# A change to a kernel

A Trainium2 kernel in raw Bass for eight cores. Each change is traced through the code before it is run; then its result is given, and at the end why.

## The inputs

From the reference program:

~~~python
D_MODEL = 1024
BATCH = 1
SEQ = 1024
DEPTH = 1
HEAD_DIM = 64
N_HEADS_A = 8
N_HEADS_B = 8
N_KV_B = 2
GQA_GROUP = N_HEADS_B // N_KV_B
D_A = N_HEADS_A * HEAD_DIM
D_B = N_HEADS_B * HEAD_DIM
D_KV_B = N_KV_B * HEAD_DIM
D_MIX = D_A + D_B
SPLITS = (D_A, 2 * D_A, 3 * D_A, 4 * D_A, 4 * D_A + D_B, 4 * D_A + D_B + D_KV_B, 4 * D_A + D_B + 2 * D_KV_B)
D_IN = 4 * D_A + 2 * D_B + 2 * D_KV_B
DIL_PATTERNS = ((128, 1), (512, 4), (2048, 16))
BLOCK = 128
GRID_W = 64
ROPE_THETA = 10000.0
N_BUCKETS = 32
MAX_DISTANCE = 1024
PLE_DIM = 256
EPS = 1e-6
NEG_INF = -1e30
kernel_name = "hybrid_dilated_gqa2drope_encoder_layer"
_drawn_inputs = setup_inputs
def setup_inputs(seed: int = 0) -> dict:
    key = jax.random.key(seed)
    ks = jax.random.split(key, 13)
    f32 = jnp.float32
    x = jax.random.normal(ks[0], (BATCH, SEQ, D_MODEL), f32)
    p = jax.random.normal(ks[1], (DEPTH, BATCH, SEQ, PLE_DIM), f32)
    ln_g = 1.0 + 0.02 * jax.random.normal(ks[2], (DEPTH, D_MODEL), f32)
    w_in = jax.random.normal(ks[3], (DEPTH, D_MODEL, D_IN), f32) * D_MODEL ** -0.5
    qn_a = 1.0 + 0.02 * jax.random.normal(ks[4], (DEPTH, HEAD_DIM), f32)
    kn_a = 1.0 + 0.02 * jax.random.normal(ks[5], (DEPTH, HEAD_DIM), f32)
    qn_b = 1.0 + 0.02 * jax.random.normal(ks[6], (DEPTH, HEAD_DIM), f32)
    kn_b = 1.0 + 0.02 * jax.random.normal(ks[7], (DEPTH, HEAD_DIM), f32)
    w_out = jax.random.normal(ks[8], (DEPTH, D_MIX, D_MODEL), f32) * D_MIX ** -0.5
    w_ple = jax.random.normal(ks[9], (DEPTH, PLE_DIM, D_MODEL), f32) * PLE_DIM ** -0.5
    w_pgate = jax.random.normal(ks[10], (DEPTH, D_MODEL, D_MODEL), f32) * D_MODEL ** -0.5
    rel_bias = 0.5 * jax.random.normal(ks[11], (N_BUCKETS, N_HEADS_A), f32)
    return {"x": x, "p": p, "ln_g": ln_g, "w_in": w_in, "qn_a": qn_a, "kn_a": kn_a,
            "qn_b": qn_b, "kn_b": kn_b, "w_out": w_out, "w_ple": w_ple,
            "w_pgate": w_pgate, "rel_bias": rel_bias}
def setup_inputs(seed=0):
    import zlib
    import numpy as np
    out = dict(_drawn_inputs(seed))
    spreads = {}
    factors = {'ln_g': 8.0,
     'qn_a': 8.0,
     'kn_a': 8.0,
     'qn_b': 8.0,
     'kn_b': 8.0,
     'rel_bias': 2.916,
     'p': 3.567,
     'w_ple': 3.582,
     'w_pgate': 5.101}
    for name, (base, spread) in spreads.items():
        noise = np.random.default_rng([zlib.crc32(name.encode()), seed]).standard_normal(out[name].shape)
        drawn = base * np.exp(spread * noise) if base else spread * noise
        out[name] = __import__('jax').numpy.asarray(drawn.astype(out[name].dtype))
    for name, factor in factors.items():
        out[name] = (out[name] * factor).astype(out[name].dtype)
    return out
~~~

## The kernel

This version passes the check below. Parts that the changes do not touch are left out, as marked.

~~~python
import math
from contextlib import ExitStack
import concourse.bass as bass
import numpy as np
from concourse import mybir
F32 = mybir.dt.float32
F32R = mybir.dt.float32r
ACT = mybir.ActivationFunctionType
ALU = mybir.AluOpType
AX = mybir.AxisListType
CORES = 8
P = 128
SEQ = 1024
D_MODEL = 1024
KT = D_MODEL // P
MT = SEQ // P
HD = 64
NA = NB = 8
NKV = 2
# ... lines 20 to 26 left out
KEYS_A = 2 * OWN + (RES - 1) * WIN
TILES_A = -(-KEYS_A // P)
LAST_A = KEYS_A - (TILES_A - 1) * P
PAD_A = TILES_A * P
# ... lines 31 to 34 left out
LAST_M = TILES_A - 1
TILE_ORDER = (LAST_M,) + tuple(range(LAST_M))
assert OWN == P and KEYS_A == 688 and TILES_A == 6 and LAST_A <= HD
# ... lines 38 to 46 left out
SLICES = []
for k in range(KT + 1):
    if k < KT:
        SLICES += [("in", k, KA, 512, TILES_A * (k == KT - 1))]
# ... lines 51 to 53 left out
def kvb(k):
    return ("in", k, KVB, 256, MT // 2 * (k == KT - 1))
# ... lines 56 to 58 left out
for step in range(KT):
# ... lines 60 to 67 left out
S_VA = len(SLICES)
SLICES += [("in", k, VA, 512, TILES_A * (k == KT - 1)) for k in range(KT)]
V_LAST = 3
STEPS += [range(S_VA + k, S_VA + k + 1) for k in range(KT - V_LAST)]
S_OUT = len(SLICES)
# ... lines 73 to 82 left out
assert S_OUT > LO_RING and (LO_RING - HI_RING) % 2 == 0
LO_CELLS = LO_RING + PAIRS - RING_PAIRS
ACC1, ACC2, ACC3 = 0, 8, 14
ACC_OUT = 20
LATE = 30
def in_pair(n):
    return S_OUT - LO_RING + 2 * n + 1 if n < LO_ONLY else S_OUT - RING_PAIRS + n
def lo_cell(s):
    if s < S_OUT:
        return s % LO_RING
    n = (s - S_OUT) % PAIRS
    return in_pair(n) % LO_RING if n < RING_PAIRS else LO_RING + n - RING_PAIRS
def by_pool(s):
    return S_OUT <= s < S_OUT + PAIRS or SLICES[s][0] == "in" and SLICES[s][2] == KVB
EARLY = 10
SPLIT_AT = {1: 10, 2: 11, 3: 12, 4: 13, 5: 14, 6: 15, 7: 16, 9: 17, 10: 18, 11: 19, 12: 20}
assert sorted(SPLIT_AT.values()) == list(range(EARLY, PAIRS))
def split_count(s):
# ... lines 101 to 108 stand in the diff
def stream_pieces():
    pieces = [("x", 0, -KT, KT + 512), ("w", 0, KA, 512), ("x", 0, 512, 512)]
    for s in range(1, S_OUT):
        _, k, c0, n, _ = SLICES[s]
        if s < S_GATES and c0 == KA:
            pieces.append(("x", k, 0, SEQ))
        pieces.append(("w", s, c0, n))
    return pieces
def stream_place(what, index, c0):
    at = 0
# ... lines 119 to 122 left out
def hybrid_layer(nc, stream, x_rows, pT, w_out, w_ple, w_pgate, rel_bias,
                 gains_c, ident_c, onehot_c, mask_c, cs_c, out):
    ctx = ExitStack()
    with ctx:
        def alloc(stack, name, shape, dt=F32):
            return stack.enter_context(nc.sbuf_tensor(name, shape, dt))
        def sem(name):
            return ctx.enter_context(nc.semaphore(name))
# ... lines 131 to 138 left out
        QBH = alloc(ctx, "QB_high", [P, NKV, NB // 2, P], F32R)
        QBL = alloc(ctx, "QB_low", [P, NKV, NB // 2, P], F32R)
        gates = alloc(ctx, "gates", [P, D_MODEL])
        x_n2 = alloc(ctx, "x_rows2", [P, D_MODEL])
        small = alloc(ctx, "small", [P, 256])
# ... lines 144 to 153 left out
        with ExitStack() as st:
            KTB = alloc(st, "KTB", [P, NKV, SEQ], F32R)
# ... lines 156 to 162 left out
        with ExitStack() as st:
            VB = alloc(st, "VB", [P, MT, NKV, 2 * HD], F32R)
# ... lines 165 to 175 left out
        with ExitStack() as st:
            alloc(st, "raw_0", [P, 8, 512])
            rawKB = alloc(st, "rawKB", [P, MT, NKV, HD])
# ... lines 179 to 181 left out
        with ExitStack() as st:
            VAT = alloc(st, "VA", [P, TILES_A, NA, 2 * HD], F32R)
        alloc(ctx, "place4", [P, TILES_A * NA * 2 * HD])
# ... lines 185 to 193 left out
        with ExitStack() as st:
            tab_k = alloc(st, "tab_k", [P, 4, MT, HD // 2])
# ... lines 196 to 199 left out
        cs = alloc(ctx, "cos_sin", [P, 2, MT, HD // 2])
# ... lines 201 to 203 left out
            hT = alloc(st, "hT", [P, KT, 2 * SEQ + HD], F32R)
        with ExitStack() as st:
            yT = alloc(st, "yT", [P, 2, KT, P], F32R)
            PT = alloc(st, "PT", [P, 2, MT, 2, P], F32R)
            U = alloc(st, "U", [P, BIASES, KEYS_A])
            ynat = alloc(st, "ynat", [P, D_MODEL])
            ysum = alloc(st, "y_sum", [P, 2, 4 * HD])
            with ExitStack() as inner:
                late_ht_in = alloc(inner, "late_ht_loaded", [P, HT_PAIRS, 2, 512])
            late_ht = alloc(st, "late_ht", [P, HT_PAIRS, 2, 512], F32R)
# ... lines 214 to 219 stand in the diff
        rstd = small[:, 26:26 + MT + 1]
        ones = small[:, 35:36]
        negmax = small[:, 40:56]
        den = small[:, 56:72]
        rden = small[:, 72:88]
        ss = small[:, 96:160].rearrange("p (i h) -> p i h", h=8)
        ssk = small[:, 160:176].rearrange("p (m h) -> p m h", h=NKV)
        relb = small[0:N_BUCKETS, 176:184]
        ps = ctx.enter_context(nc.psum_tensor("ps", [P, 8, 512], F32))
        gain_set = sem("gain_set")
        ident_in = sem("ident_in")
        warm_set = sem("warm_set")
        bias_in = sem("bias_in")
        tables_in = sem("tables_in")
        x_in = [sem(f"x_in{k}") for k in range(KT)]
        xn_in = [sem(f"xn_in{i}") for i in range(ROW_BUFFERS)]
        xn_sq = sem("xn_sq")
        x_first = [sem(f"x_first{i}") for i in range(2)]
        relb_split, onehot_set = sem("relb_split"), sem("onehot_set")
        x_hi, x_lo = sem("x_hi"), sem("x_lo")
        w_in_s = [sem(f"w_in_s{i}") for i in range(LO_CELLS)]
        w_hi, w_lo_pool, w_lo_dve = sem("w_hi"), sem("w_lo_pool"), sem("w_lo_dve")
        w_used, acc_ready = sem("w_used"), sem("acc_ready")
        strip_mm, strip_add, strip_out = sem("strip_mm"), sem("strip_add"), sem("strip_out")
        u_in = [sem(f"u_in{i}") for i in range(BIASES)]
        dve, pool = sem("dve"), sem("pool")
        ones_set = sem("ones_set")
        stat_sum = sem("stat_sum")
        x_root, rstd_ready = sem("x_root"), sem("rstd_ready")
        raw_act, raw_dve = sem("raw_act"), sem("raw_dve")
        item_sq, item_red, item_root, item_norm = sem("item_sq"), sem("item_red"), sem("item_root"), sem("item_norm")
# ... lines 251 to 257 stand in the diff
        s_ready, max_done, exp_done = sem("s_ready"), sem("max_done"), sem("exp_done")
        t_ready, pt_hi, pv_done = sem("t_ready"), sem("pt_hi"), sem("pv_done")
        pt_lo = sem("pt_lo")
        den_inv, gate_div, y_read, y_done = sem("den_inv"), sem("gate_div"), sem("y_read"), sem("y_done")
        yt_ready, yt_hi, yt_lo = sem("yt_ready"), sem("yt_hi"), sem("yt_lo")
        own_in, p_in, p_split = sem("own_in"), sem("p_in"), sem("p_split")
        xn_add, xn_t, xn_hi, xn_lo = sem("xn_add"), sem("xn_t"), sem("xn_hi"), sem("xn_lo")
        gate_ready = sem("gate_ready")
        sig_done, out_calc, out_dma = sem("sig_done"), sem("out_calc"), sem("out_dma")
# ... lines 267 to 273 left out
        def high(s):
            n, w = (s - S_OUT) % PAIRS, SLICES[s][3]
            if s < S_OUT:
# ... lines 277 to 282 left out
        def low(s):
            n, w = (s - S_OUT) % PAIRS, SLICES[s][3]
            if s < S_OUT or n < RING_PAIRS:
                return lo_ring[:, lo_cell(s), 0:w]
            return (late_ht, late_kb, late_vb)[late_place(n)][:, n - (IN_HT, IN_KB, IN_VB)[late_place(n)], 1, 0:w]
        def loaded(s):
            n, w = (s - S_OUT) % PAIRS, SLICES[s][3]
            if s < S_OUT or n < RING_PAIRS:
                return lo_ring_in[:, lo_cell(s), 0:w]
            return (late_ht_in, late_kb_in, late_vb_in)[late_place(n)][:, n - (IN_HT, IN_KB, IN_VB)[late_place(n)], 1, 0:w]
        def wait_used(eng, s):
            if SLICES[s][4]:
                eng.wait_ge(acc_ready, sum(q[4] for q in SLICES[:s + 1]))
# ... lines 296 to 299 left out
        def high_free(eng, s):
            if HI_RING <= s < S_OUT:
                wait_used(eng, s - HI_RING)
        def low_free(eng, s):
            n = s - S_OUT
# ... lines 305 to 309 left out
            elif n < IN_KB:
                eng.wait_ge(acc_ready, ACC_OUT)
# ... lines 312 to 321 left out
        def strip_bank(b):
            return ps[0:NA, 7 - b % 2, :]
        def item_bank(j):
            return ps[:, 7 - j % 2, :]
        def item_rows(i):
            return slice(0, HD if i == LAST_M else P)
        def stat_of(m):
            return slice(MT, MT + 1) if m == LAST_M else slice(m, m + 1)
        def item_sum_at(step):
            return SUM_STEP.index(step) if step in SUM_STEP else None
        def item_at(step):
            return ITEM_STEPS.index(step) if step in ITEM_STEPS else None
        def by_act(slices):
            return [s for s in slices if not by_pool(s)]
        def slices_of(step):
            if step < KT - 3:
                return by_act(STEPS[step + 2])
# ... lines 339 to 345 stand in the diff
            if i < TILES_A:
                n = P if i != TILES_A - 1 else LAST_A
                return [(bank[ROWS[g], :].rearrange("p (j n) -> p j n", n=P)[:, :, 0:n],
                         KTA[ROWS[g], g, :, i * P:i * P + n]) for g in range(2)]
            if i < 8:
                high = QAH if i == 6 else QBH
                return [(bank[ROWS[g], :].rearrange("p (j n) -> p j n", n=P), high[ROWS[r], g])
                        for g in range(2) for r in (g, 1 - g)]
            return [(bank[ROWS[g], :], KTB[ROWS[g], g, 512 * (i - 8):512 * (i - 8) + 512]) for g in range(NKV)]
        def item_lows(j):
            i = ITEM_ORDER[j]
            if i < TILES_A:
                return [(src, high, KTA[ROWS[1 - g], g, :, i * P:i * P + src.shape[2]])
                        for g, (src, high) in enumerate(item_highs(j))]
            if i < 8:
                low = QAL if i == 6 else QBL
                return [(src, high, low[ROWS[g], g]) for g, (src, high) in enumerate(item_highs(j)[::2])]
            return [(src, high, KTB[ROWS[1 - g], g, 512 * (i - 8):512 * (i - 8) + 512])
                    for g, (src, high) in enumerate(item_highs(j))]
# ... lines 365 to 371 left out
        def tiles_of(u):
            return TILES_A if u >= NB else MT
# ... lines 374 to 382 left out
        def s_banks(u):
            b = 6 if u % 2 == 0 else 0
            return ps[:, b:b + 2, :].rearrange("p b n -> p (b n)")
        def t_tiles(u, b):
            return range(4 * b, min(4 * b + 4, tiles_of(u)))
        def pt_place(u, b, part):
            n = len(t_tiles(u, b))
            return (ps[:, 2 + b, 0:n * P].rearrange("p (t q) -> p t q", q=P), PT[:, u % 2, 4 * b:4 * b + n, part, :])
        def y_bank(g):
            return ps[:, 4 + g % 2, :].rearrange("p (i d) -> p i d", d=2 * HD)
        def y_cols(g):
            c0 = D_MODEL // 2 + 256 * g if g < 2 else 256 * (g - 2)
            return slice(c0, c0 + 256)
        YT_PARTS = (((4, 5, 6, 7), 2), ((0, 1), 3), ((2, 3), 4))
        YT_BANKS = (6, 6, 1)
        OUT_BANKS = (7, 0)
        def yt_place(n, part):
# ... lines 400 to 406 stand in the diff
        def out_cols(n):
            c, c0, c1, _ = PARTS[n]
            return slice(512 * c + c0, 512 * c + c1)
        block = ctx.enter_context(nc.Block())
        @block.sync
        def _(sp):
            def piece(what, index, c0):
                at, n = stream_place(what, index, c0)
                return stream[at:at + P * n].rearrange("(p n) -> p n", n=n)
# ... lines 416 to 423 left out
            for s in range(S_GATES):
                _, k, c0, _, _ = SLICES[s]
                if s == 0:
# ... lines 427 to 431 left out
                    continue
# ... lines 433 to 437 left out
            for dst, src, arrived in constants:
                sp.dma_start(dst, src).then_inc(arrived, 16)
            for s in range(STEPS[1].stop, S_OUT + 2):
# ... lines 441 to 443 left out
            for s in range(S_OUT + 2, S_OUT + 8):
                load_slice(s)
            sp.wait_ge(kb_norm, 1)
# ... lines 447 to 457 left out
            for s in range(S_OUT + 8, S_OUT + IN_KB):
# ... lines 459 to 463 left out
            for s in range(S_OUT + IN_KB, S_OUT + IN_VB):
                load_slice(s)
            load_bias(BIASES)
            for s in range(S_OUT + IN_VB, S_OUT + PAIRS):
# ... lines 468 to 470 left out
            for s in range(S_OUT + PAIRS, NS):
                load_slice(s)
            for n in range(len(PARTS)):
                sp.wait_ge(out_calc, n + 1)
                sp.dma_start(out[:, out_cols(n)], ofin[:, out_cols(n)]).then_inc(out_dma, 16)
            sp.wait_ge(out_dma, 16 * len(PARTS))
        @block.gpsimd
        def _(gp):
            n = [0]
            def link(ins):
                n[0] += 1
                ins.then_inc(pool, 1)
                gp.wait_ge(pool, n[0])
            gp.memset(msx, 1.0)
            gp.memset(ones, 1.0).then_inc(ones_set, 1)
            def zero_pad(j):
                if j < 2:
                    gp.wait_ge(t_ready, 2 * (NB - 2 + j) + 2)
                gp.memset(probs[:, j * PAD_A + KEYS_A:(j + 1) * PAD_A], 0.0).then_inc(pad_zero, 1)
            def split_slice(s):
                slice_in(gp, s)
                high_free(gp, s)
                link(gp.tensor_copy(high(s), loaded(s)))
                gp.tensor_tensor(low(s), loaded(s), high(s).bitcast(F32), ALU.subtract).then_inc(w_lo_pool, 1)
            def divide_gate(g):
                gt = gates[:, y_cols(g)].rearrange("p (i d) -> p i d", d=HD)
                gp.wait_ge(den_inv, g + 1)
                gp.wait_ge(gate_silu, 1)
                gp.tensor_tensor(gt, gt, rden[:, 4 * g:4 * g + 4].unsqueeze(2).broadcast_to([P, 4, HD]), ALU.mult)\
                    .then_inc(gate_div, 1)
            def gate_heads(g):
                gp.wait_ge(y_read, g + 1)
                gp.wait_ge(gate_div, g + 1)
                gp.tensor_tensor(ynat[:, y_cols(g)], ysum[:, g % 2, :], gates[:, y_cols(g)], ALU.mult)\
                    .then_inc(y_done, 1)
            def split_p():
                gp.wait_ge(p_in, 16)
                link(gp.tensor_copy(pTr[:, 0], pTs[:, :, :]))
                gp.tensor_tensor(pTr[:, 1], pTs[:, :, :], pTr[:, 0].bitcast(F32), ALU.subtract).then_inc(p_split, 1)
            for s in range(S_GATES, S_VA):
                if s == STEPS[2].stop:
                    gp.wait_ge(bias_in, 48)
# ... lines 513 to 519 stand in the diff
                if u == NB - 1:
                    zero_pad(0)
                if u % 4 == 1 and u >= 5:
                    gate_heads(u // 4 - 1)
                if u == NB - 1:
                    zero_pad(1)
                if u % 4 == 3 and u < UNITS - 1:
                    divide_gate(u // 4)
                if u == 0:
                    zero_pad(2)
                if u == 8:
                    split_p()
                if u in SPLIT_AT:
                    split_slice(S_OUT + SPLIT_AT[u])
# ... lines 534 to 536 left out
        def _(act):
            def hi_slice(s):
                slice_in(act, s)
                high_free(act, s)
                act.activation(high(s), loaded(s), ACT.Copy).then_inc(w_hi, 1)
# ... lines 542 to 550 left out
            act.wait_ge(ones_set, 1)
            act.activation(small[:, 36:37], ones, ACT.Sqrt)
            for s in range(S_GATES):
                _, k, col, _, _ = SLICES[s]
                if s == 0:
                    for c in range(2):
                        c0, c1 = 512 * c, 512 * c + 512
                        act.wait_ge(x_first[c], 16)
                        act.activation(x_part(0, 0, c0, c1), x_raw(0, c0, c1), ACT.Copy, scale=x_raw(0, -KT, 1 - KT))\
# ... lines 560 to 562 left out
                    continue
                if col == KA:
                    act.wait_ge(gain_set, 1)
                    act.wait_ge(x_in[k], 16)
                    act.activation(x_part(0, k, 0, SEQ), x_raw(k, 0, SEQ), ACT.Copy, scale=gT[:, k:k + 1])\
# ... lines 568 to 576 left out
            for m in range(0, 8, 2):
                act.wait_ge(acc_ready, ACC1 + m + 1)
                act.activation(raw[:, m, :], ps[:, m, :], ACT.Copy).then_inc(raw_act, 1)
# ... lines 580 to 586 left out
            def item_rooted(j):
                i = ITEM_ORDER[j]
                rows = item_rows(i)
                act.wait_ge(item_red, j + 1)
                act.wait_ge(stat_sum, 3 if 4 <= i < TILES_A else 2 if 1 <= i < 4 else 1)
                act.activation(ss[rows, i, :], ss[rows, i, :], ACT.Sqrt,
                               bias=eps64[rows, stat_of(i if i < TILES_A else 0)]).then_inc(item_root, 1)
            def item_high(j):
                act.wait_ge(item_t, j + 1)
                if j == 8:
                    act.wait_ge(strip_out, 16)
                for src, dst in item_highs(j):
                    ins = act.activation(dst, src, ACT.Copy)
# ... lines 600 to 616 stand in the diff
                    act.activation(gates[:, 512 * c:512 * c + 512], ps[:, 4 + c, :], ACT.Copy,
                                   scale=rstd[:, 0:1]).then_inc(gate_done, 1)
            def kb_square():
                act.wait_ge(kb_raw, MT // 2)
                act.wait_ge(item_norm, ITEM_ORDER.index(7) + 1)
                act.activation(rope_tmp[:, :, :].rearrange("p t n -> p (t n)"),
                               rawKB[:, :, :, :].rearrange("p m h d -> p (m h d)"), ACT.Square).then_inc(kb_sq, 1)
            for step in range(2 * KT):
                if step < KT and item_sum_at(step - 1) is not None:
                    item_rooted(item_sum_at(step - 1))
                if step == 6:
# ... lines 628 to 639 stand in the diff
                    item_squares(item_sum_at(step + 1))
                for s in slices_of(step):
                    hi_slice(s)
                if item_at(step) is not None and step != KT - 1:
                    item_high(item_at(step))
                for m in SQUARES.get(step, ()):
                    square_rows(m)
                for m in SQUARES.get(step, ()):
                    if m + ROW_BUFFERS < MT:
                        load_rows(m + ROW_BUFFERS)
                if step == KT:
                    kb_square()
# ... lines 652 to 660 stand in the diff
                rows, src = slice(0, P), ps[:, m, :]
                if m == LAST_M:
                    act.activation(va_end[:, :], ps[HD:, m, :], ACT.Copy).then_inc(va_end_out, 1)
                    act.wait_ge(va_end_sum, 1)
                    rows, src = slice(0, HD), va_end[:, :]
                act.activation(VAT[rows, m, :, 0:HD], src.rearrange("p (h d) -> p h d", d=HD), ACT.Copy,
                               scale=rstd[rows, stat_of(m)]).then_inc(va_hi, 1)
            def exp(u):
                dilated = unit(u)[0]
                act.wait_ge(max_done, u + 1)
# ... lines 671 to 673 left out
                src = e if dilated else s_banks(u)
                act.activation(e, src, ACT.Exp, bias=negmax[:, u:u + 1], scale=-1.0, accum_out=den[:, u:u + 1])\
                    .then_inc(exp_done, 1)
            def pt_high(u, b):
                act.wait_ge(t_ready, 2 * u + b + 1)
                if u >= 2 and b == 0:
                    act.wait_ge(pv_done, u - 1)
                src, dst = pt_place(u, b, 0)
                act.activation(dst, src, ACT.Copy).then_inc(pt_hi, 1)
            def yt_high(n):
                act.wait_ge(yt_ready, n + 1)
# ... lines 685 to 691 stand in the diff
                    pt_high(0, 0)
                    pt_high(0, 1)
                va_high(m)
            for u in range(UNITS):
                if u == UNITS - 3:
                    yt_high(0)
                for b in range(2 if u else 0):
                    pt_high(u, b)
                if u + 2 < UNITS:
                    exp(u + 2)
            yt_high(1)
            for q in range(PAIRS, LATE):
                if q == PAIRS + 3:
                    yt_high(2)
                hi_slice(S_OUT + q)
            for c in range(2):
                act.wait_ge(xn_t, c + 1)
                act.activation(xnT[:, 0, 4 * c:4 * c + 4, :], ps[:, 2 + c, :].rearrange("p (j n) -> p j n", n=P),
                               ACT.Copy).then_inc(xn_hi, 1)
            for q in range(LATE, NS - S_OUT):
                hi_slice(S_OUT + q)
            for n in range(len(PARTS)):
# ... lines 714 to 716 left out
        def _(dv):
# ... lines 718 to 729 left out
            def tables():
# ... lines 731 to 734 left out
                for t, (tab, odd) in enumerate(((0, 0), (1, 1), (1, 0), (0, 1))):
                    dv.tensor_tensor(tab_q[:, t], cs[:, tab, 0], gains[:, 2, odd::2], ALU.mult)
                    ins = dv.tensor_tensor(tab_k[:, t], cs[:, tab],
                                           gains[:, 3, odd::2].unsqueeze(1).broadcast_to([P, MT, HD // 2]),
# ... lines 739 to 767 left out
            for m in range(1, 8, 2):
                dv.wait_ge(acc_ready, ACC1 + m + 1)
                if m == LAST_M:
                    link(dv.tensor_copy(raw[0:HD, m, :], ps[HD:, m, :]))
                    dv.tensor_tensor(raw[0:HD, m, :], ps[0:HD, m, :], raw[0:HD, m, :], ALU.add).then_inc(raw_dve, 1)
                elif m < 7:
                    dv.tensor_copy(raw[:, m, :], ps[:, m, :]).then_inc(raw_dve, 1)
                else:
                    dv.tensor_copy(raw[:, m, :].rearrange("p (j g d) -> p g j d", g=NKV, d=HD),
                                   ps[:, m, :].rearrange("p (g j d) -> p g j d", g=NKV, d=HD)).then_inc(raw_dve, 1)
# ... lines 778 to 784 left out
            def item_sums(j):
                i = ITEM_ORDER[j]
                dv.wait_ge(item_sq, j + 1)
                rows = item_rows(i)
                dv.tensor_reduce(ss[rows, i, :], sq[rows, j % 2, :].rearrange("p (h d) -> p h d", d=HD), AX.X, ALU.add)\
                    .then_inc(item_red, 1)
# ... lines 791 to 808 left out
            def item_low(j):
                dv.wait_ge(item_hi, j + 1)
                for src, high, dst in item_lows(j):
                    ins = dv.tensor_tensor(dst, src, high.bitcast(F32), ALU.subtract)
                ins.then_inc(item_lo, 1)
            def strip_sum(b):
                n0, n1 = 512 * b, min(512 * b + 512, STRIP)
                dv.wait_ge(strip_mm, b + 1)
                dv.tensor_tensor(strip_s[:, n0:n1], strip_bank(b)[:, 0:n1 - n0], strip_s[:, n0:n1], ALU.add)\
                    .then_inc(strip_add, 1)
            def row_stats(c0, c1):
                dv.wait_ge(xn_sq, min(c1, MT))
                if c1 > MT:
# ... lines 822 to 831 stand in the diff
            def dense_key_sums():
                dv.wait_ge(kb_sq, 1)
                kb2 = rope_tmp[:, :, :].rearrange("p t n -> p (t n)").rearrange("p (i d) -> p i d", d=HD)
                link(dv.tensor_reduce(ssk.rearrange("p m h -> p (m h)"), kb2, AX.X, ALU.add))
                dv.tensor_tensor(ssk, ssk, eps64[:, 0:MT].unsqueeze(2).broadcast_to([P, MT, NKV]), ALU.add)\
                    .then_inc(kb_sum, 1)
            def dense_keys():
                kb = rawKB[:, :, :, :].rearrange("p m h d -> p (m h) d")
                dv.wait_ge(kb_root, 1)
                link(dv.reciprocal(ssk, ssk))
                link(dv.tensor_tensor(kb, kb, ssk.rearrange("p m h -> p (m h)").unsqueeze(2)
                                      .broadcast_to([P, MT * NKV, HD]), ALU.mult))
                tmp = rope_tmp[:, :, :].rearrange("p t (m h d) -> p t m h d", h=NKV, d=HD // 2)
                rope(rawKB[:, :, :, 0::2], rawKB[:, :, :, 1::2],
                     lambda t: tab_k[:, t].unsqueeze(2).broadcast_to([P, MT, NKV, HD // 2]),
                     tmp[:, 0], tmp[:, 1]).then_inc(kb_norm, 1)
            for step in range(2 * KT):
                if step < KT and item_sum_at(step - 1) is not None:
# ... lines 850 to 879 stand in the diff
                    dense_key_sums()
                if step == KT + 1:
                    dense_keys()
            def va_low(i):
                m = TILE_ORDER[i]
                rows, src = slice(0, P), ps[:, m, :]
                if m == LAST_M:
                    dv.wait_ge(va_end_out, 1)
                    dv.tensor_tensor(va_end[:, :], ps[0:HD, m, :], va_end[:, :], ALU.add).then_inc(va_end_sum, 1)
                    rows, src = slice(0, HD), va_end[:, :]
                dv.wait_ge(va_hi, i + 1)
                dv.scalar_tensor_tensor(out=VAT[rows, m, :, HD:], in0=src.rearrange("p (h d) -> p h d", d=HD),
                                        scalar=rstd[rows, stat_of(m)], in1=VAT[rows, m, :, 0:HD].bitcast(F32),
                                        op0=ALU.mult, op1=ALU.subtract).then_inc(va_lo, 1)
            def largest(u):
# ... lines 895 to 903 left out
                dv.tensor_tensor_reduce(out=probs_of(u), in0=s_banks(u)[:, 0:KEYS_A], in1=bias,
                                        scale=1.0, scalar=3e38, op0=ALU.add, op1=ALU.min,
                                        accum_out=negmax[:, u:u + 1]).then_inc(max_done, 1)
            def pt_low(u, b):
                dv.wait_ge(pt_hi, 2 * u + b + 1)
                src, dst = pt_place(u, b, 1)
                dv.tensor_tensor(dst, src, pt_place(u, b, 0)[1].bitcast(F32), ALU.subtract).then_inc(pt_lo, 1)
# ... lines 911 to 920 left out
            def yt_low(i):
                dv.wait_ge(yt_hi, i + 1)
                src, dst = yt_place(i, 1)
                dv.tensor_tensor(dst, src, yt_place(i, 0)[1].bitcast(F32), ALU.subtract).then_inc(yt_lo, 1)
            for m in range(TILES_A):
# ... lines 926 to 929 left out
                if m == TILES_A - 1:
# ... lines 931 to 947 left out
            def add_x(c):
                cols = slice(512 * c, 512 * c + 512)
                dv.wait_ge(acc_ready, ACC_OUT + c + 1)
                if c == 0:
                    dv.wait_ge(own_in, 16)
                dv.tensor_tensor(xnew[:, cols], ps[:, OUT_BANKS[c], :], xo[:, cols], ALU.add).then_inc(xn_add, 1)
            def xn_low():
                for c in range(2):
                    dv.wait_ge(xn_hi, c + 1)
                    dv.tensor_tensor(xnT[:, 1, 4 * c:4 * c + 4, :], ps[:, 2 + c, :].rearrange("p (j n) -> p j n", n=P),
                                     xnT[:, 0, 4 * c:4 * c + 4, :].bitcast(F32), ALU.subtract).then_inc(xn_lo, 1)
            for q in range(PAIRS, NS - S_OUT):
# ... lines 960 to 967 left out
                lo_slice(S_OUT + q)
            for i, (c, c0, c1, _) in enumerate(PARTS):
                cols = out_cols(i)
                dv.wait_ge(sig_done, i + 1)
                link(dv.tensor_tensor(sg[:, cols], ps[:, 4 + c, c0:c1], sg[:, cols], ALU.mult))
                dv.tensor_tensor(ofin[:, cols], sg[:, cols], xnew[:, cols], ALU.add).then_inc(out_calc, 1)
        @block.tensor
        def _(pe):
# ... lines 976 to 983 left out
            def project(s, tiles, bank0, used=True):
                _, k, _, w, done = SLICES[s]
                rhs = [high(s), low(s)]
                for m in tiles:
                    if w == 512:
                        dst, first, signal = ps[:, bank0 + m, :], k == 0, bool(done)
                    else:
                        dst = ps[:, m // 2, w * (m % 2):w * (m % 2) + w]
                        first, signal = k == 0 and m % 2 == 0, done and m % 2 == 1
                    if k == 0:
                        bank_free(s, bank0 + m if w == 512 else m // 2)
                    if w == 512 and m == LAST_M:
                        ins = product_last(dst, k, rhs, first, k == KT - 1)
                    else:
                        ins = product(dst, [x_part(part, k, m * P, (m + 1) * P) for part in range(2)],
                                      rhs, first, k == KT - 1, w != 512)
                    if signal:
                        ins.then_inc(acc_ready, 1)
                if used and not done:
                    ins.then_inc(w_used, 1)
            def bank_free(s, b):
                if s < S_GATES:
                    return
# ... lines 1007 to 1013 stand in the diff
            for _ in range(WARM_UP):
                pe.matmul(ps[:, 0, 0:WARM_COLS], gates[:, 0:P], gates[:, 0:WARM_COLS], start=True, stop=True)
            def first_slice(k):
                w_parts = [high(k), low(k)]
                for part_x, part_w in ((0, 0), (1, 0), (0, 1)):
                    for m in range(TILES_A):
                        if part_x + part_w == 0 and m % 4 == 0:
                            pe.wait_ge(x_hi, k + 2 if k else m // 4 + 1)
                            pe.wait_ge(w_hi, k + 1)
# ... lines 1023 to 1026 left out
                        if m < LAST_M:
                            pe.matmul(ps[:, m, :], x_part(part_x, k, m * P, (m + 1) * P), w_parts[part_w],
                                      start=k + part_x + part_w == 0, stop=False)
                product_last(ps[:, LAST_M, :], k, w_parts, k == 0, False)\
                    .then_inc(w_used, 1)
            for s in range(S_GATES):
                _, k, c0, _, _ = SLICES[s]
                if s < 2:
                    first_slice(s)
                    continue
# ... lines 1037 to 1039 left out
                project(s, range(TILES_A) if c0 == KA else (0,), {KA: 0, QA: 6, QB: 7}[c0])
# ... lines 1041 to 1053 left out
            def transpose_item(j):
                i = ITEM_ORDER[j]
                if j < 8:
                    pe.wait_ge(item_norm, j + 1)
                else:
                    pe.wait_ge(kb_norm, 1)
                if j < 3:
                    pe.wait_ge(strip_add, j + 1)
                if j >= 2:
                    pe.wait_ge(item_lo, j - 1)
                for t in range(4):
                    if i < 8:
                        src = raw[item_rows(i), i, t * P:(t + 1) * P]
                    else:
                        src = rawKB[:, 4 * (i - 8) + t, :, :].rearrange("p h d -> p (h d)")
                    n = src.shape[0]
                    ins = pe.transpose(item_bank(j)[:, t * P:t * P + n], src, ident[0:n, 0:n])
                ins.then_inc(item_t, 1)
            def scores(u):
# ... lines 1073 to 1077 left out
                    pe.wait_ge(va_lo, 3)
                else:
                    pe.wait_ge(exp_done if u - 2 < NB else max_done, u - 1)
                for c0 in (0, 512):
                    c1 = min(c0 + 512, keys_of(u))
                    dst = s_banks(u)[:, c0:c1]
                    high, low = (QAH, QAL) if dilated else (QBH, QBL)
                    keys = KTA[:, g, pair, c0:c1] if dilated else KTB[:, g, c0:c1]
                    pe.matmul(dst, high[:, g, pair, :], keys, start=True, stop=False)
                    ins = pe.matmul(dst, low[:, g, pair, :], keys, start=False, stop=True)
# ... lines 1088 to 1098 stand in the diff
            def transpose_probs(u):
                pe.wait_ge(exp_done, u + 1)
                if u >= NB:
                    pe.wait_ge(pad_zero, min(u - NB + 2, 3))
                for b in range(2):
                    if u >= 1:
                        pe.wait_ge(pt_lo, 2 * (u - 1) + b + 1)
                    elif b == 0:
                        pe.wait_ge(va_lo, 5)
                    for kt in t_tiles(u, b):
                        ins = pe.transpose(ps[:, 2 + b, (kt % 4) * P:(kt % 4 + 1) * P],
                                           padded_of(u)[:, kt * P:(kt + 1) * P], ident[:, :])
                    ins.then_inc(t_ready, 1)
            def values(u):
                dilated, h, _, _ = unit(u)
# ... lines 1114 to 1119 stand in the diff
                    pe.wait_ge(va_zero, 1)
                for kt in range(tiles_of(u)):
                    v = VAT[:, kt, h, :] if dilated else VB[:, kt, h // 4, :]
                    for part in range(2):
                        ins = pe.matmul(y_bank(u // 4)[:, u % 4, :], PT[:, u % 2, kt, part, :], v,
                                        start=kt + part == 0, stop=kt + part == tiles_of(u))
                ins.then_inc(pv_done, 1)
            def transpose_y(n):
                blocks, groups = YT_PARTS[n]
                pe.wait_ge(y_done, groups)
# ... lines 1130 to 1133 left out
                for j in blocks:
                    ins = pe.transpose(ps[:, YT_BANKS[n], (j % 4) * P:(j % 4 + 1) * P],
                                       ynat[:, j * P:(j + 1) * P], ident[:, :])
                ins.then_inc(yt_ready, 1)
            last = (S_OUT - 3, S_OUT - 2, S_OUT - 1)
            for s in last:
                wait_split(pe, s)
            for i, m in enumerate(TILE_ORDER):
                if i == 2:
                    scores(0)
                for s in last:
                    project(s, (m,), 0, i == TILES_A - 1)
                    if i == 4 and s == last[0]:
                        scores(1)
                    if i == TILES_A - 1 and s == last[0]:
                        scores(2)
                    if i == TILES_A - 1 and s == last[1]:
                        transpose_probs(0)
            out_at = [0]
            def out_product():
                s = S_OUT + out_at[0]
# ... lines 1155 to 1161 left out
                ins = product(ps[:, OUT_BANKS[c], :], [yT[:, part, k, :] for part in range(2)],
                              [high(s), low(s)], k == 4, k == 3)
                ins.then_inc(acc_ready if SLICES[s][4] else w_used, 1)
# ... lines 1165 to 1185 left out
            def embed(c):
                for k in range(2):
                    s = S_PLE + 2 * c + k
                    wait_split(pe, s)
                    ins = product(ps[:, 4 + c, :], [pTr[:, part, k, :] for part in range(2)],
                                  [high(s), low(s)], k == 0, k == 1)
                    ins.then_inc(acc_ready if SLICES[s][4] else w_used, 1)
            def transpose_xnew(c):
                pe.wait_ge(xn_add, c + 1)
                for j in range(4):
                    ins = pe.transpose(ps[:, 2 + c, j * P:(j + 1) * P],
# ... lines 1197 to 1203 left out
            for n, (c, c0, c1, _) in enumerate(PARTS):
# ... lines 1205 to 1235 left out
def shape_constants(core):
# ... lines 1237 to 1247 left out
    return {"ident_c": np.eye(P, dtype=np.float32), "onehot_c": np.concatenate([onehot, onehot]),
            "mask_c": np.repeat(mask[None, :], NA, axis=0),
            "cs_c": np.stack([f(ang).astype(np.float32).reshape(MT, P, HD // 2).transpose(1, 0, 2)
# ... lines 1251 to 1267 left out
    for core in range(CORES):
# ... lines 1269 to 1282 left out
    for core in range(CORES):
        out[0, token_order(core)[:OWN]] = res.results[core]["out_d"]
    return out
~~~

## The check

Each version is built for the chip and then run in the instruction-level simulator with its race detector on. The run must end, and the outputs must be finite and agree with the reference within bounds. A version can fail by a data race, a semaphore race, a deadlock, NaN or inf, wrong values, a read of memory that it has not written, or a refusal by the build. The simulator fills memory that was never written with NaN and refuses most reads of bytes that still belong to an earlier tile. The race detector takes semaphore waits and drains, with what follows from them, as order. Queue order serves between TensorE's matmuls and transposes, except in the row-tile case below; on another engine it does not order a compute instruction's write after an earlier compute instruction's read, whatever the distance. It also counts as data races, when nothing orders them, two engines on one PSUM bank and 32-partition quadrant, reads included; two matmuls from different row tiles of one tiling mode into one bank and quadrant; and two Pool instructions in which different Q7 cores both read or both write the same 16 partitions, the cores being counted from each operand's start partition. A wait on an engine's compute instruction covers its earlier compute instructions. Most reads of SBUF or PSUM bytes last written under another tensor's name are refused, padding included.

## Change 1, to the kernel above

~~~diff
--- before.py
+++ after.py
@@ -101,8 +101,8 @@
     return sum(by_pool(q) == by_pool(s) for q in range(s + 1))
 ITEM_ORDER = (0, 6, 7, 1, 2, 3, 4, 5, 8, 9)
 SUM_STEP = (0, 1, 2, 4, 5, 6, 7, 8)
-STRIP_STEPS = {1: 0, 2: 1, 4: 2}
-ITEM_STEPS = (2, 3, 5, 6, 7, 8, 9, 10, 13, 14)
+STRIP_STEPS = {1: 0, 2: 1, 3: 2}
+ITEM_STEPS = (2, 3, 5, 6, 7, 8, 9, 10, 12, 13)
 ROW_BUFFERS = 3
 SQUARES = {0: (0,), 1: (1, 2), 2: (3,), 3: (4,), 4: (5, 6), 5: (7,)}
 STATS = {0: (0, 1), 3: (1, 4), 5: (4, MT + 1)}
@@ -214,6 +214,7 @@
             pTs = alloc(st, "pT_stage", [P, 2, P])
             pTr = alloc(st, "pT_split", [P, 2, 2, P], F32R)
         xn = x_n + [x_n2]
+        rawV = x_n2[:, :].rearrange("p (m c) -> p m c", c=NKV * HD)
         gT = small[:, 0:8]
         msx = small[:, 8:8 + MT + 1]
         eps64 = small[:, 17:17 + MT + 1]
@@ -251,7 +252,8 @@
         kb_sq, kb_sum, kb_root, kb_norm = sem("kb_sq"), sem("kb_sum"), sem("kb_root"), sem("kb_norm")
         gate_silu = sem("gate_silu")
         item_t, item_hi, item_lo = sem("item_t"), sem("item_hi"), sem("item_lo")
-        kb_raw, vb_hi, vb_lo, gate_done = sem("kb_raw"), sem("vb_hi"), sem("vb_lo"), sem("gate_done")
+        kb_raw, v_raw, gate_done = sem("kb_raw"), sem("v_raw"), sem("gate_done")
+        vb_hi, vb_lo = sem("vb_hi"), sem("vb_lo")
         va_end_out, va_end_sum = sem("va_end_out"), sem("va_end_sum")
         va_hi, va_lo = sem("va_hi"), sem("va_lo")
         low_zero, pad_zero, va_zero = sem("low_zero"), sem("pad_zero"), sem("va_zero")
@@ -339,7 +341,7 @@
             gates_7 = by_act(STEPS[KT - 1])
             if step < KT - 1:
                 return gates_7[:2] if step == KT - 3 else gates_7[2:] + [S_VA]
-            return range(S_VA + step - KT + 2, min(S_VA + step - KT + 3, S_OUT))
+            return [S_VA + k for k in {KT - 1: (1,), KT: (2,), KT + 1: (3, 4), KT + 2: (5,), KT + 3: (6, 7)}.get(step, ())]
         ROWS = [slice(0, HD), slice(HD, P)]
         def item_highs(j):
             i, bank = ITEM_ORDER[j], item_bank(j)
@@ -400,7 +402,7 @@
             blocks = YT_PARTS[n][0]
             bank = ps[:, YT_BANKS[n], :].rearrange("p (j n) -> p j n", n=P)
             return bank[:, blocks[0] % 4:blocks[0] % 4 + len(blocks)], yT[:, part, blocks[0]:blocks[-1] + 1, :]
-        PARTS = ((0, 0, 512, 6), (1, 0, 256, 7), (1, 256, 512, 0))
+        PARTS = ((0, 0, 512, 6), (1, 0, 384, 7), (1, 384, 512, 0))
         def gate_bank(n):
             _, c0, c1, bank = PARTS[n]
             return ps[:, bank, 0:c1 - c0]
@@ -513,7 +515,7 @@
                     gp.tensor_copy(onehot[:, :], onehot_in[:, :]).then_inc(onehot_set, 1)
                 if by_pool(s):
                     split_slice(s)
-            gp.wait_ge(kb_norm, 1)
+            gp.wait_ge(vb_lo, MT)
             for s in range(S_OUT, S_OUT + EARLY):
                 split_slice(s)
             for u in range(UNITS):
@@ -600,17 +602,17 @@
                 ins.then_inc(item_hi, 1)
             item_squares(0)
             item_squares(1)
-            def kv_out():
+            def keys_out():
                 for b in range(MT // 2):
                     act.wait_ge(acc_ready, ACC2 + b + 1)
                     kv = ps[:, b, :].rearrange("p (t c) -> p t c", t=2)
                     act.activation(rawKB[:, 2 * b:2 * b + 2, :, :].rearrange("p t h d -> p t (h d)"),
                                    kv[:, :, 0:NKV * HD], ACT.Copy).then_inc(kb_raw, 1)
-                    for t in range(2):
-                        m = 2 * b + t
-                        act.activation(VB[:, m, :, 0:HD],
-                                       kv[:, t, NKV * HD:].rearrange("p (h d) -> p h d", d=HD),
-                                       ACT.Copy, scale=rstd[:, m:m + 1]).then_inc(vb_hi, 1)
+            def vb_high():
+                act.wait_ge(v_raw, MT // 2)
+                for m in range(MT):
+                    act.activation(VB[:, m, :, 0:HD], rawV[:, m, :].rearrange("p (h d) -> p h d", d=HD),
+                                   ACT.Copy, scale=rstd[:, m:m + 1]).then_inc(vb_hi, 1)
             def gates_out():
                 for c in range(2):
                     act.wait_ge(acc_ready, ACC2 + 5 + c)
@@ -628,12 +630,12 @@
                     act.wait_ge(stat_sum, 3)
                     act.activation(rstd, msx, ACT.Sqrt).then_inc(x_root, 1)
                 if step == KT - 1:
+                    keys_out()
+                    item_high(item_at(step))
                     act.wait_ge(rstd_ready, 1)
-                    kv_out()
+                    gates_out()
                     item_rooted(6)
-                    item_high(item_at(step))
                     item_squares(7)
-                    gates_out()
                 if step == KT:
                     item_rooted(7)
                 if item_sum_at(step + 1) is not None and 0 < step < KT - 1:
@@ -652,9 +654,12 @@
                 if step == KT + 1:
                     act.wait_ge(kb_sum, 1)
                     act.activation(ssk, ssk, ACT.Sqrt).then_inc(kb_root, 1)
-                if step == KT + 4:
+                if step == KT + 3:
                     act.wait_ge(gate_done, 2)
                     act.activation(gates[:, :], gates[:, :], ACT.Silu).then_inc(gate_silu, 1)
+                    vb_high()
+                    act.wait_ge(ones_set, 1)
+                    act.activation(small[:, 36:37], ones, ACT.Exp)
             def va_high(i):
                 m = TILE_ORDER[i]
                 act.wait_ge(acc_ready, ACC3 + i + 1)
@@ -685,7 +690,7 @@
                 src, dst = yt_place(n, 0)
                 act.activation(dst, src, ACT.Copy).then_inc(yt_hi, 1)
             for m in range(TILES_A):
-                if m == 2:
+                if m == 3:
                     exp(0)
                 if m == TILES_A - 1:
                     exp(1)
@@ -822,10 +827,15 @@
                     link(dv.tensor_copy(msx[0:HD, MT:], msx[P - HD:, MT - 1:MT]))
                 link(dv.tensor_scalar(msx[:, c0:c1], msx[:, c0:c1], 1.0 / D_MODEL, EPS, ALU.mult, ALU.add))
                 dv.tensor_scalar(eps64[:, c0:c1], msx[:, c0:c1], HD * EPS, None, ALU.mult).then_inc(stat_sum, 1)
+            def values_out():
+                for b in range(MT // 2):
+                    dv.wait_ge(acc_ready, ACC2 + b + 1)
+                    kv = ps[:, b, :].rearrange("p (t c) -> p t c", t=2)
+                    dv.tensor_copy(rawV[:, 2 * b:2 * b + 2, :], kv[:, :, NKV * HD:]).then_inc(v_raw, 1)
             def vb_low():
                 for m in range(MT):
-                    dv.wait_ge(vb_hi, 2 * (m // 2) + 2)
-                    src = ps[:, m // 2, :].rearrange("p (t g h d) -> p t g h d", t=2, g=2, d=HD)[:, m % 2, 1]
+                    dv.wait_ge(vb_hi, m + 1)
+                    src = rawV[:, m, :].rearrange("p (h d) -> p h d", d=HD)
                     dv.scalar_tensor_tensor(out=VB[:, m, :, HD:], in0=src, scalar=rstd[:, m:m + 1],
                                             in1=VB[:, m, :, 0:HD].bitcast(F32), op0=ALU.mult,
                                             op1=ALU.subtract).then_inc(vb_lo, 1)
@@ -850,30 +860,36 @@
                     item_normed(item_sum_at(step - 1))
                 if step == KT:
                     item_normed(7)
+                if step == KT - 1:
+                    values_out()
                 if item_sum_at(step) is not None and step < KT:
                     item_sums(item_sum_at(step))
                 if step == 6:
                     dv.wait_ge(x_root, 1)
                     dv.reciprocal(rstd, rstd).then_inc(rstd_ready, 1)
                     dv.wait_ge(rstd_ready, 1)
-                if step in STRIP_STEPS:
+                if step in STRIP_STEPS and step < 3:
                     strip_sum(STRIP_STEPS[step])
                 if step == KT - 1:
-                    vb_low()
+                    item_low(item_at(step))
                     item_normed(6)
-                    item_low(item_at(step))
-                    item_sums(7)
                 for s in slices_of(step):
                     lo_slice(s)
+                if step == 3:
+                    strip_sum(STRIP_STEPS[step])
+                if step == KT - 1:
+                    item_sums(7)
+                if step == KT + 3:
+                    vb_low()
                 if step == 0:
                     row_stats(*STATS[step])
                     bias_table()
                     tables()
+                if item_at(step) is not None and step != KT - 1:
+                    item_low(item_at(step))
                 if step == KT + 5:
                     dv.wait_ge(item_t, N_ITEMS)
                     dv.memset(VAT[HD:, LAST_M].bitcast(F32), 0.0).then_inc(va_zero, 1)
-                if item_at(step) is not None and step != KT - 1:
-                    item_low(item_at(step))
                 if step in STATS and step:
                     row_stats(*STATS[step])
                 if step == KT:
@@ -1007,7 +1023,8 @@
                 if s < S_VA:
                     pe.wait_ge(raw_dve if b % 2 else raw_act, b // 2 + 1)
                 elif b < 4:
-                    pe.wait_ge(vb_lo, 2 * b + 2)
+                    pe.wait_ge(kb_raw, b + 1)
+                    pe.wait_ge(v_raw, b + 1)
                 else:
                     pe.wait_ge(gate_done, b - 3)
             pe.wait_ge(warm_set, 1)
@@ -1088,11 +1105,16 @@
                 ins.then_inc(s_ready, 1)
             pe.wait_ge(ident_in, 16)
             for step in range(2 * KT):
-                if item_at(step) is not None:
+                if item_at(step) is not None and step != KT + 4:
                     transpose_item(item_at(step))
                 for s in STEPS[step] if step < len(STEPS) else ():
                     c0 = SLICES[s][2]
                     wait_split(pe, s)
+                    if step == KT + 4:
+                        project(s, range(3), 0, False)
+                        transpose_item(item_at(step))
+                        project(s, range(3, TILES_A), 0)
+                        continue
                     project(s, range({KVB: MT, VA: TILES_A}.get(c0, 1)), {GA: 4, GB: 5}.get(c0, 0))
                     if s == STEPS[step][0] and step in STRIP_STEPS:
                         strip(STRIP_STEPS[step])
@@ -1114,6 +1136,7 @@
                 pe.wait_ge(pt_lo, 2 * u + 2)
                 if u == 0:
                     pe.wait_ge(va_lo, TILES_A)
+                    pe.wait_ge(vb_lo, MT)
                 if u % 4 == 0 and u >= 8:
                     pe.wait_ge(y_read, u // 4 - 1)
                 if u == NB:
~~~

### Trace

1. The hunks, in order.
- `STRIP_STEPS`, `ITEM_STEPS`: strip 2 moves to step 3; items 8 and 9 move to steps 12 and 13.
- `rawV`: a view [P, 8, 128] of `x_n2` [P, 1024].
- Semaphores: `v_raw` is new.
- `slices_of`: the V_A splits go to steps 7 to 11 as (1), (2), (3,4), (5), (6,7).
- `PARTS`: parts 1 and 2 become 384 and 128 columns, on banks 7 and 0.
- Pool: `kb_norm` wait becomes `vb_lo, MT`.
- ACT: `kv_out` splits into `keys_out` (banks 0 to 3) and `vb_high` (from `rawV`); step 7 is reordered; Silu, `vb_high` and a dummy Exp come at step 11; `exp(0)` moves to m == 3.
- DVE: `values_out` copies banks 0 to 3 into `rawV`; `vb_low` reads `rawV`; step order changes.
- PE: `bank_free` waits on `kb_raw` and `v_raw`; step 12 is split around a transpose; `values(0)` waits `vb_lo, MT`.

2. Strip 2: `strip_bank(2)` is `ps[0:NA, 7 - 2 % 2, :]`, bank 7. Item 0 also sits in bank 7 and is transposed at step 2. DVE runs `item_low(0)` in step 2. The PE waits inside `strip` are left out, so whether it waits for that read is not visible. Item 1 goes to bank 6; item 2, at step 5, waits `strip_add, 3`, which DVE's `strip_sum` at step 3 supplies. No fault follows from the printed lines.

3. Who used `x_n2` before `rawV`? `xn = x_n + [x_n2]` with three row buffers puts rows 2 and 5 in it. Row 5 is squared by ACT at step 4. DVE's `row_stats(4, MT + 1)` at step 5 does `dv.wait_ge(xn_sq, min(c1, MT))`, that is 8, ahead of `values_out` at step 7. The old reads are thus ordered before the new writes. The view is 8 × 128 = 1024 columns under the same tensor name, and `vb_high` waits `v_raw` ≥ 4 before reading it. That use of the buffer is sound.

4. `keys_out` against `values_out`. At step 7 ACT does, for b = 0 to 3, `act.wait_ge(acc_ready, ACC2 + b + 1)` and then reads `kv[:, :, 0:NKV * HD]`, a part of `ps[:, b, :]`. DVE does, for the same b, `dv.wait_ge(acc_ready, ACC2 + b + 1)` and then reads `kv[:, :, NKV * HD:]` of the same `ps[:, b, :]`. With ACC2 = 8 the values are 9, 10, 11, 12 on both engines. Columns are disjoint: in each half-bank of 256 columns, keys 0 to 127 and values 128 to 255. Both cover all 128 partitions.

5. Does anything order the two reads? Bank 0: both engines are released by the same increment to 9. DVE's copy waits on no `kb_raw`; ACT's copy waits on no `v_raw`. Bank 2: both at 11, again nothing between them. Bank 3: both at 12. Going back on DVE in step 7: `item_normed(5)` comes first, and its body is left out; the ACT partner it needs is `item_rooted(5)`, issued at the head of ACT's step 7, before `keys_out`. So that exchange does not order `keys_out` before `values_out`. Going forward on DVE: `item_sums(6)`, then `item_low(5)`, which waits `item_hi`, an ACT increment after `keys_out`; it comes after `values_out` on DVE, too late. On ACT, the first thing that depends on DVE after `values_out` is `item_rooted(6)` through `item_red` ≥ 7, after `keys_out`. PE's `bank_free` waits both `kb_raw` and `v_raw`, which orders only the later overwriting by V_A.

6. Is a pair of reads harmful? The Trainium skill's PSUM page says that ScalarE and VectorE reading one bank × quadrant together raises `PSUM_COLLISION`, disjoint columns included, and the check counts reads. The former code avoided this: ACT read keys and values of a bank, and DVE's `vb_low` waited `vb_hi, 2 * (m // 2) + 2`, after both value copies of that bank. That wait left with the hunk, and no replacement stands before DVE's read. This is an unordered pair on banks 0 to 3, all four quadrants.

7. Could a hang come earlier? PE at step 7 transposes item 5, which needs `item_norm` 6 from DVE's step 7 head, before `values_out`. PE then projects the gate slices, whose ACT splits belong to steps 5 and 6. ACT then runs `keys_out`, `item_high(5)` (`item_t` 6 is done), `gates_out`, `item_rooted(6)` (`item_red` 7 from DVE, after `values_out`), `item_squares(7)`. DVE runs `item_low(5)`, `item_normed(6)`, the slice, `item_sums(7)` (`item_sq` 8). Each wait is met by something earlier, so this step has no cycle.

8. Later steps. PE at step 12 projects tiles 0 to 2 unsignalled, transposes item 8 (needs `kb_norm`, DVE step 9, and `item_lo` 7, DVE step 9), then tiles 3 to 5 with the one `w_used`. ACT's step 11 slices 6 and 7 may wait on ring use whose depth is left out; a wait on PE's step 12 still finds item 8's inputs already made. V_A slices 0 to 7 are each split once: slice 0 at step 6, then 1; 2; 3, 4; 5; 6, 7. `vb_high` on ACT follows at step 11, and `vb_low` on DVE waits `vb_hi, m + 1`.

9. Pool now waits `vb_lo` 8, which DVE posts at step 11, after `dense_keys` at step 9, so the `kb_norm` order on DVE is kept. `exp(0)` at m == 3 follows `scores(0)` at PE's i == 2; tile 2's `va_high` needs only ACC3 + 3, produced by PE right after. No cycle appears.

10. `PARTS`: columns 512 + 0 to 384 and 512 + 384 to 512 cover the second half exactly; 384 and 128 fp32 each fit one bank. The dummy Exp writes `small[:, 36:37]`, outside the listed slices (35:36 and 40:56 are its neighbours). Both are clean.

11. Weighing: the ACT and DVE reads of banks 0 to 3 are released by the same `acc_ready` value with no order either way, a bank conflict on any schedule the detector considers. Values would otherwise be right, and no deadlock or unwritten read shows. The forecast is a data race between `keys_out` and `values_out`.

Verdict before the run: it fails with a data race (chance of passing: 4 in 100).

### Result

The version failed with a data race.

~~~text
PsumBankConflict: PSUM bank conflict (core 0): DVE READ(ps) and the earlier Activation READ(ps) both use PSUM bank 0, partitions 0-31, and nothing orders them: the earlier instruction is Activation instruction #98 and engine DVE is only synchronized with Activation instructions through #97.
Prior Instruction I-666 : ACT Activation wait:S[acc_ready]>=9 out=[dt.float32@rawKB_set:[[1024, 128], [1, 256]]] in=[dt.float32@ps_set:[[4096, 128], [256, 2], [1, 128]], 0, 1, 0] func=ActivationFunctionType.Copy  update:S[kb_raw]++1
Current Instruction I-1157 : DVE TensorCopy wait:S[acc_ready]>=9 out=[dt.float32@x_rows2_set:[[1024, 128], [1, 256]]] in=[dt.float32@ps_set+128:[[4096, 128], [256, 2], [1, 128]]]  update:S[v_raw]++1
~~~

## Trying a fix

Steps 4 to 6 found this fault. ACT's I-666 in `keys_out` and DVE's I-1157 in `values_out` both wait `acc_ready` >= 9 and read bank 0. A repair must order them for each of banks 0 to 3; `kb_raw` at b + 1 already counts ACT's read.

~~~diff
--- before.py
+++ after.py
@@ -830,5 +830,5 @@
             def values_out():
                 for b in range(MT // 2):
-                    dv.wait_ge(acc_ready, ACC2 + b + 1)
+                    dv.wait_ge(kb_raw, b + 1)
                     kv = ps[:, b, :].rearrange("p (t c) -> p t c", t=2)
                     dv.tensor_copy(rawV[:, 2 * b:2 * b + 2, :], kv[:, :, NKV * HD:]).then_inc(v_raw, 1)
~~~

`kb_raw` b + 1 comes after ACT's read of bank b and, through ACT's own wait, after the matmuls, so the order to PE stays. ACT needs nothing from DVE's `values_out` before its fourth increment, and `item_norm` 6 is posted earlier, so no cycle arises. What remains is a second fault behind the first, likely in the left-out waits of `strip` or in later uses of `x_n2`; the patch itself is low in risk. Chance of passing: 84 in 100.

The patched version passed the check.

The run confirms the order for banks 0 to 3 in the simulator, not on a chip. The patch cures the fault: each DVE value copy starts after ACT's key copy of that bank, so their overlap on one bank is given up. The `kb_raw` wait in `bank_free` is now implied by `v_raw`. The forecast's doubt about `strip` and `x_n2` guessed at left-out lines, and the run found no second fault.

## Why change 1 failed

The check's rule decides it: two engines on one PSUM bank and 32-partition quadrant, reads included, must be ordered, and disjoint columns do not help.

The base kernel was protected by `dv.wait_ge(vb_hi, 2 * (m // 2) + 2)`: `vb_hi` was incremented after ACT's key and value copies of that bank.

On a chip. The fault can do harm where the two reads overlap: the Trainium skill's PSUM page reports ScalarE-read with VectorE-read on one bank and quadrant raising `PSUM_COLLISION`, disjoint columns included, and colliding reads mostly returning wrong data.

The trace in hindsight. The forecast was right. Steps 4 to 6 decided it. Steps 5 and 7 miscount the item of step 7: `ITEM_STEPS.index(7)` is 4, so `item_low(5)` and `item_high(5)` are `item_low(4)` and `item_high(4)`, and the PE transposes item 4, which needs `item_norm` 5, posted by DVE at step 6; ACT then waits for `item_t` 5. Neither conclusion changes, since `item_low(4)` still comes after `values_out` and its `item_hi` wait still refers to an increment after `keys_out`. Step 9's "tile 2" is index 2 of `TILE_ORDER`, which is tile 1; the threshold ACC3 + 3 is right. Step 2 rested on the left-out body of `strip`, step 5 partly on that of `item_normed`, and step 8 on the left-out ring depth. The patched version's pass settles, for the simulator, the doubts on strip order, deadlock and the later steps, whose lines it shares.

To carry over. When a change splits the evacuation of one PSUM bank between ScalarE and VectorE, check that, where both reads touch one 32-partition quadrant, a chain of waits orders one engine's read after the other's completion; waiting only on the producer's semaphore leaves the two reads unordered, and disjoint columns do not help.
